# A change to a kernel

A Trainium2 kernel in raw Bass. Each change is traced through the code before it is run; then its result is given, and at the end why.

## The inputs

From the reference program:

~~~python
D_MODEL = 1024
BATCH = 1
SEQ = 256
DEPTH = 2
ROPE_THETA = 10000.0
EPS = 1e-6
LN_EPS = 1e-5
MLA_H = 8
MLA_NOPE = 64
MLA_ROPE = 32
MLA_V = 64
Q_LORA = 256
KV_LORA = 128
ATTN_BLOCK = 128
GDN_H = 4
GDN_DK = 128
GDN_DV = 128
CONV_W = 4
GDN_CHUNK = 64
ML_H = 4
ML_DK = 64
ML_DV = 128
ML_CHUNK = 64
SWA_H = 8
SWA_KV = 2
SWA_D = 64
WINDOW = 128
N_EXPERTS = 64
N_GROUPS = 8
TOPK_GROUPS = 4
TOP_K = 8
D_EXPERT = 256
D_SHARED = 256
ROUTED_SCALE = 2.5
DISPATCH_BLOCK = 128
DN_ALPHA = (2 * DEPTH) ** 0.25
DN_BETA = (8 * DEPTH) ** -0.25
EV_SIZES = (Q_LORA, KV_LORA + MLA_ROPE, GDN_H * GDN_DK, GDN_H * GDN_DK, GDN_H * GDN_DV, GDN_H, GDN_H, GDN_H * GDN_DV)
OD_SIZES = (ML_H * ML_DK, ML_H * ML_DK, ML_H * ML_DV, ML_H, ML_H, ML_H * ML_DV, SWA_H * SWA_D, SWA_KV * SWA_D, SWA_KV * SWA_D)
EV_IN = sum(EV_SIZES)
OD_IN = sum(OD_SIZES)
EV_MIX = MLA_H * MLA_V + GDN_H * GDN_DV
OD_MIX = ML_H * ML_DV + SWA_H * SWA_D
kernel_name = "hybrid_mla_gdn_mlstm_swa_moe_deepnorm"
~~~

The reference program's inputs, by name, type and shape:

~~~text
x: float32 [1, 256, 1024]
positions: int32 [1, 256]
ev_w_in: float32 [1, 1024, 2472]
mla_q_norm: float32 [1, 256]
mla_w_qb: float32 [1, 256, 768]
mla_kv_norm: float32 [1, 128]
mla_w_kvb: float32 [1, 128, 1024]
gdn_conv: float32 [1, 4, 1536]
gdn_a_log: float32 [1, 4]
gdn_dt_bias: float32 [1, 4]
gdn_norm: float32 [1, 128]
ev_w_out: float32 [1, 1024, 1024]
od_w_in: float32 [1, 1024, 2312]
mlstm_b_i: float32 [1, 4]
mlstm_b_f: float32 [1, 4]
mlstm_norm: float32 [1, 512]
swa_sinks: float32 [1, 8]
od_w_out: float32 [1, 1024, 1024]
ln1_g: float32 [2, 1024]
ln1_b: float32 [2, 1024]
router_w: float32 [2, 1024, 64]
router_b: float32 [2, 64]
moe_w_gate: float32 [2, 64, 1024, 256]
moe_w_up: float32 [2, 64, 1024, 256]
moe_w_down: float32 [2, 64, 256, 1024]
shared_w_gate: float32 [2, 1024, 256]
shared_w_up: float32 [2, 1024, 256]
shared_w_down: float32 [2, 256, 1024]
ln2_g: float32 [2, 1024]
ln2_b: float32 [2, 1024]
~~~

## The kernel

This version passes the check below. Parts that the changes do not touch are left out, as marked.

~~~python
from contextlib import ExitStack
import numpy as np
import concourse.bass as bass
from concourse import mybir
F32 = mybir.dt.float32
BF16 = mybir.dt.bfloat16
F32R = mybir.dt.float32r
I32 = mybir.dt.int32
ALU = mybir.AluOpType
ACT = mybir.ActivationFunctionType
AX = mybir.AxisListType
P = 128
D = 1024
S = 256
NT = S // P
KD = D // P
BANK = 512
N_EXP = 64
# ... lines 19 to 22 left out
FE = 256
KF = FE // P
CAPACITY = 32
SLOTS = NT * CAPACITY
PAIRS = N_EXP // 2
MAX_OVER = 64
RESID_OFFSET = 221120
SHARED_OFFSET = 204736
# ... lines 31 to 38 left out
NEG = -1e30
# ... lines 40 to 46 left out
LH, LK, LV = 4, 64, 128
# ... lines 48 to 85 left out
def persistent(ctx, nc):
    def sb(name, shape, dt=F32):
        return ctx.enter_context(nc.sbuf_tensor(name, shape, dt))
    k = named()
    k.x = sb("x_tokens", [P, NT, D])
# ... lines 91 to 93 left out
    k.w_down_both = sb("w_down_ring", [P, 4, KF, D])
    k.w_down = [k.w_down_both[:, i] for i in range(4)]
    k.ln = sb("ln_gain_bias", [P, 2, D])
# ... lines 97 to 107 left out
    k.gate_bias = sb("mlstm_gate_bias", [LH, 2])
    k.ident = sb("identity", [P, P])
    k.ident_bf = sb("identity_bf", [P, P], BF16)
    k.ones = sb("ones", [P, P])
# ... lines 112 to 125 stand in the diff
    nc.vector.memset(k.ones_bf[:], 1.0)
    nc.vector.memset(k.no_later[:], 0.0)
# ... lines 128 to 134 stand in the diff
def constants_gpsimd(nc, k, s, pool):
    step = Chain(pool, s.constants)
    step(nc.gpsimd.iota(k.slot_no[:], [[1, CAPACITY]], base=1, channel_multiplier=0,
                        allow_small_or_imprecise_dtypes=True))
    step(nc.gpsimd.iota(k.pass_no[:], [[1, 1]], base=0, channel_multiplier=1,
                        allow_small_or_imprecise_dtypes=True))
    pool.wait_ge(s.zeros, 1)
    step(nc.gpsimd.affine_select(out=k.ident[:], in_=k.ident[:], pattern=[[-1, P]],
                                 compare_op=ALU.not_equal, fill=1.0, base=0, channel_multiplier=1))
    step(nc.gpsimd.tensor_copy(k.ident_bf[:], k.ident[:]))
    step(nc.gpsimd.affine_select(out=k.before_bf[:], in_=k.ones_bf[:], pattern=[[1, P]],
                                 compare_op=ALU.is_gt, fill=0.0, base=0, channel_multiplier=-1))
    step(nc.gpsimd.affine_select(out=k.earlier8[:], in_=k.earlier8[:], pattern=[[1, GROUPS], [-1, GROUPS]],
                                 compare_op=ALU.is_gt, fill=0.0, base=0, channel_multiplier=0))
    step(nc.gpsimd.affine_select(out=k.upto[:], in_=k.ones[:], pattern=[[1, P]],
                                 compare_op=ALU.is_ge, fill=0.0, base=0, channel_multiplier=-1))
    step(nc.gpsimd.affine_select(out=k.no_later[:, P:2 * P], in_=k.no_later[:, P:2 * P], pattern=[[-1, P]],
                                 compare_op=ALU.is_ge, fill=NEG, base=0, channel_multiplier=1))
    step(nc.gpsimd.affine_select(out=k.no_later_T[:], in_=k.no_later_T[:], pattern=[[1, P]],
                                 compare_op=ALU.is_ge, fill=NEG, base=0, channel_multiplier=-1))
    step(nc.gpsimd.affine_select(out=k.off_strict[:], in_=k.off_strict[:], pattern=[[-1, P]],
                                 compare_op=ALU.is_gt, fill=-NEG, base=0, channel_multiplier=1))
    step(nc.gpsimd.affine_select(out=k.block8[:], in_=k.block8[:], pattern=[[-8, P // 8], [0, 8]],
# ... lines 158 to 168 stand in the diff
                                          ALU.mult, ALU.add)
def statistics(nc, dve, step, w, t, half):
    return nc.vector.bn_stats(w.bn[:, t, half, :], w.resid[:, t, half * BANK:(half + 1) * BANK])
def gain_centred(nc, k, w, t, centre, op):
# ... lines 173 to 178 left out
                total=sb("total", [P, 1]), off_mean=sb("off_mean", [P, 1]), squares=sb("squares", [P, 1]))
EXPERT_SEMAPHORES = dict(
    experts="router gu0 gu1 dn0 dn1 dn_extra",
    moe="mixed variance1 root1 normed1 tables shared_w shared_wd xT_psum xT dve x_high parts logits scores selected places "
# ... lines 183 to 189 stand in the diff
    sp.dma_start(k.w_up[slot][:].rearrange("p a k f -> p (a k f)").unsqueeze(1).unsqueeze(1),
                 d.moe_up[layer, bass.ds(pair, 1), :, bass.ds(which, 1)].rearrange("i p j n -> p i j n")).then_inc(sem, 16)
def load_down(sp, place, d, layer, pair, which, sem):
    sp.dma_start(place.rearrange("p j n -> p (j n)").unsqueeze(1).unsqueeze(1),
# ... lines 194 to 207 left out
def output_and_experts(nc, k, d, layer, x, s, border, chunks, mixer, out=None, fetch_next=None):
    end = STAGE_OFFSET
    def at(name, shape, dt, offset):
        return nc.alloc_sbuf_tensor_at(f"moe{layer}_{name}", shape, dt, offset=offset)
    def sb(name, shape, dt=F32):
        nonlocal end
        place, size = end, int(np.prod(shape[1:])) * (2 if dt is BF16 else 4)
        end += -(-size // 32) * 32
        assert end <= SHARED_OFFSET
        return at(name, shape, dt, place)
    w1 = named(**layer_norm_tiles(lambda n, sh: sb(f"mix_{n}", sh), at("mix_resid", [P, NT, D], F32, RESID_OFFSET)))
    w = named(**layer_norm_tiles(sb, at("resid", [P, NT, D], F32, RESID_OFFSET)))
    x_low = at("x_low", [P, NT, KD, P], F32R, RESID_OFFSET)
    x_high = sb("x_high", [P, NT, KD, P], F32R)
    match = sb("match", [P, NT, 8, CAPACITY], F32R)
    match_bf = sb("match_bf", [P, 8, NT, CAPACITY], BF16)
    quad_gates = sb("quad_gates", [P, NT, 8, 3], BF16)
    xsel = sb("x_selected", [P, KD, 8 * SLOTS])
# ... lines 226 to 232 stand in the diff
    slot_gate = sb("slot_gate", [P, 4])
    hT = at("hT", [P, KF * P], F32, end)
    score = sb("score", [P, NT, N_EXP])
    biased = sb("biased", [P, NT, N_EXP])
# ... lines 237 to 262 left out
    back_i = at("back_i", [P, MAX_OVER, 4], I32, SHARED_OFFSET + 15 * D)
    back = at("back", [P, MAX_OVER, 4], F32, SHARED_OFFSET + 13 * D)
    shifted = at("shifted", [P, NT, 2], F32, SHARED_OFFSET + 14 * D)
    extra_down_both = at("w_down_extra", [P, 2, KF, D], F32, SHARED_OFFSET - 2 * 4 * KF * D)
# ... lines 267 to 277 left out
    def pe_up(slots, i, taken=None):
        for kk in range(KD):
            if taken is not None and kk == KD - 2:
                nc.tensor.wait_ge(s.xsel_a, taken)
            if taken is not None and kk == KD - 1:
# ... lines 283 to 288 left out
    def pe_gather(taken, matched):
        pe_wait = nc.tensor.wait_ge
        pe_wait(s.match, matched)
        for kk in range(KD):
            if kk >= 3:
                pe_wait((s.xsel_a, s.xsel_b)[(kk - 3) % 2], taken + (kk - 3) // 2 + 1)
            for t in range(NT):
                cols = slice(t * 8 * CAPACITY, (t + 1) * 8 * CAPACITY)
                for part in (x_high, x_low):
                    last = nc.tensor.matmul(k.psum[:, gather_bank[kk], cols], part[:, t, kk, :],
                                            match[:, t].rearrange("p e s -> p (e s)"), start=part is x_high, stop=part is x_low)
            last.then_inc((s.gather_a, s.gather_b)[kk % 2], 1)
    def pe_gather_two(bank):
        for c in range(4):
            for t in range(NT):
                cols = slice(c * P + t * 2 * CAPACITY, c * P + (t + 1) * 2 * CAPACITY)
                for part in (x_high, x_low):
                    last = nc.tensor.matmul(k.psum[:, bank, cols], part[:, t, 4 * (bank - 4) + c, :],
                                            match[:, t, 0:2, :].rearrange("p e s -> p (e s)"), start=part is x_high,
                                            stop=part is x_low)
# ... lines 309 to 313 left out
    def pe_slot_gates(pairs=4):
        for j in range(pairs):
            for e in range(2):
                for t in range(NT):
                    own = (e * NT + t) * CAPACITY
                    last = nc.tensor.matmul(k.psum[own:own + CAPACITY, 7, 3 * j:3 * j + 3], match_bf[:, 2 * j + e, t, :],
                                            quad_gates[:, t, 2 * j + e, :], start=True, stop=True)
        return last
    def pe_turn(early=False):
        for j in range(KF):
            last = nc.tensor.transpose(k.psum[:, turn_bank(early), j * P:(j + 1) * P], h[:, j * P:(j + 1) * P], k.ident[:])
        return last
    def pe_turn_match(pairs=4):
        for i in range(pairs):
# ... lines 328 to 339 stand in the diff
            for e in range(2):
                last = nc.tensor.matmul(k.psum[e * SLOTS:(e + 1) * SLOTS, bank, :], hT[:, j * P + e * SLOTS:j * P + (e + 1) * SLOTS],
                                        places[e][:, j, half * BANK:(half + 1) * BANK],
                                        start=j == 0, stop=j == KF - 1)
# ... lines 344 to 347 left out
    def sync(sp):
# ... lines 349 to 355 left out
        sp.dma_start(k.mixT[:].rearrange("p k t -> p (k t)"), d.shared_down[layer]).then_inc(s.shared_wd, 16)
        sp.wait_ge(s.normed1, NT)
        for i, src in enumerate((d.ln2_g, d.ln2_b)):
            sp.dma_start(k.ln[:, i, :], src[layer:layer + 1].to_broadcast([P, D])).then_inc(s.tables, 16)
# ... lines 360 to 373 left out
        with sp.Fori(3, PAIRS // 2) as i:
# ... lines 375 to 379 left out
        with sp.If(n_over > 0):
            sp.wait_ge(s.combined, PAIRS)
            with sp.Fori(0, (n_over + 1) // 2) as i:
                experts = [sp.value_load(k.over_dram[bass.ds(2 * i + j, 1), 0:1], min_val=0,
                                         max_val=N_EXP - 1) for j in range(2)]
                sp.wait_ge(s.combined, i + PAIRS + 2)
# ... lines 386 to 388 left out
        if fetch_next is not None:
            fetch_next(sp)
        if out is not None:
# ... lines 392 to 394 left out
            sp.dma_start(out[P:, 0:BANK], k.x[:, 1, 0:BANK]).then_inc(s.stored, 16)
            sp.wait_ge(s.stored, 48)
    def tensor(pe):
# ... lines 398 to 400 left out
        for t in range(NT):
            mixer.mixed_tile(pe, t)
            for half in range(2):
                output_product(nc, k, t, half, chunks, begin=False).then_inc(s.mixed, 1)
        def turn_x(t):
            pe.wait_ge(s.normed1, t + 1)
            for b in range(2):
                for c in range(4):
                    last = nc.tensor.transpose(k.psum[:, 4 + b, c * P:(c + 1) * P], k.x[:, t, 4 * b + c:D:KD], k.ident[:])
# ... lines 410 to 417 left out
        def shared_up(t, rows):
            for kk in rows:
# ... lines 420 to 432 left out
        last = nc.tensor.matmul(k.psum[0:MAX_OVER, 0, 2 * N_EXP:(2 + NT) * N_EXP], k.ones_bf[:, 0:MAX_OVER], chosen,
                                start=True, stop=True)
# ... lines 435 to 442 left out
        def shared_down(t, half):
            for j in range(KF):
                nc.tensor.matmul(k.psum[:, 2 * t + half, :], shT[:, t, j, :], shared_wd[:, j, half * BANK:(half + 1) * BANK],
                                 start=False, stop=True, skip_group_check=True)
        def first_two_pairs():
# ... lines 448 to 453 left out
            pe_turn(early=True).then_inc(s.turned, 1)
# ... lines 455 to 457 left out
            pe_turn_match().then_inc(s.match_turned, 1)
            pe.wait_ge(s.turned_sb, 1)
# ... lines 460 to 465 left out
                for j in range(KF):
                    last = nc.tensor.transpose(k.psum[:, 6, (t * KF + j) * P:(t * KF + j + 1) * P],
                                               sh[:, t, j * P:(j + 1) * P], k.ident[:])
            last.then_inc(s.shared_hT_psum, 1)
# ... lines 470 to 478 stand in the diff
            pe_down(k.w_down[2:4], 1, 7).then_inc(s.down_b, 1)
            pe.wait_ge(s.shared_hT, 1)
        def pair(q, i, first=False, final=False):
            p, par = 4 * q + i, i % 2
# ... lines 483 to 489 left out
            pe.wait_ge(s.low_a, p)
            pe.wait_ge(s.low_b, p)
            pe.wait_ge(s.matchT, q + 1 if i else q)
            if i == 3 and not final:
                pe_gather(4 * (q + 1), q + 2)
                pe.wait_ge(s.quad_gates, q + 2)
# ... lines 496 to 508 stand in the diff
            if first and i == 2:
                pe.wait_ge(s.shared_wd, 16)
                shared_down(0, 0)
                shared_down(0, 1)
            pe.wait_ge(s.turned_sb, p + 1)
# ... lines 514 to 531 left out
            pair(QUADS - 1, i, final=True)
        pe.wait_ge(s.table_back, 16)
        n_over = pe.value_load(k.over_dram[0:1, 2:3], min_val=0, max_val=MAX_OVER)
        pair(QUADS - 1, 3, final=True)
        shared_down(1, 0)
# ... lines 537 to 551 stand in the diff
                pe_slot_gates(1)
                pe_gather_two(4)
                pe_gather_two(5).then_inc(s.gather_a, 1)
                pe.wait_ge(s.xsel_a, i + 4 * QUADS + 1)
                pe.wait_ge(s.xsel_b, i + 4 * QUADS + 1)
                pe.wait_ge(gu[1], 64 * i + 16 * (PAIRS // 2) + 16 + 64)
                pe_up((2, 3), 0).then_inc(s.up, 1)
                pe.wait_ge(s.h, i + PAIRS + 1)
                pe_turn(early=True)
                pe_turn_match(1).then_inc(s.turned, 1)
                pe.wait_ge(s.turned_sb, 2 * i + PAIRS + 2)
# ... lines 563 to 569 stand in the diff
        mixer.scalar(act)
        act.wait_ge(s.eps, 1)
        nc.scalar.activation(w1.early[:], w1.ln_eps[:], ACT.Sqrt)
        def root1(t):
# ... lines 574 to 576 left out
        def take_xT(t):
            for b in range(2):
                act.wait_ge(s.xT_psum, 2 * t + b + 1)
                nc.scalar.copy(k.xT[:, 4 * b:4 * b + 4, t * P:(t + 1) * P],
                               k.psum[:, 4 + b, :].rearrange("p (c n) -> p c n", c=4)).then_inc(s.xT, 1)
        def high_part(t):
            act.wait_ge(s.normed1, t + 1)
            nc.scalar.copy(x_high[:, t], k.x[:, t, :].rearrange("p (c k) -> p k c", k=KD)).then_inc(s.x_high, 1)
# ... lines 585 to 600 left out
        def take_selected(taken):
            for c in range(KD // 2):
                act.wait_ge(s.gather_a, taken + c + 1)
                nc.scalar.copy(filled(2 * c), gathered(2 * c)).then_inc(s.xsel_a, 1)
        take_selected(0)
        def take_silu(p):
            act.wait_ge(s.up, p + 1)
            nc.scalar.activation(silu[:], up_ps[:, 0:FE], ACT.Silu).then_inc(s.silu, 1)
        def take_turned(p, early=False):
            act.wait_ge(s.turned, p + 1)
# ... lines 611 to 620 stand in the diff
            act.wait_ge(s.down_b, p + 1)
            nc.scalar.copy(high[:, BANK:], last_ps).then_inc(s.high_b, 1)
        def pair(q, i, final=False):
            p = 4 * q + i
# ... lines 625 to 655 left out
        with act.If(n_over > 0):
            with act.Fori(0, (n_over + 1) // 2) as i:
                act.wait_ge(s.gather_a, i + 4 * QUADS + 1)
                for to, of in zip(two_filled(0), two_gathered(4)):
                    last = nc.scalar.copy(to, of)
                last.then_inc(s.xsel_a, 1)
                act.wait_ge(s.up, i + PAIRS + 1)
# ... lines 663 to 671 stand in the diff
        if layer == 0:
            act.wait_ge(border.cleared, 1)
        nc.scalar.activation(w.early[:], w.ln_eps[:], ACT.Sqrt)
        last_root(act, 0)
        if out is not None:
# ... lines 677 to 680 left out
            nc.scalar.activation(w.off_mean[:], w.total[:], ACT.Copy, scale=-1.0 / D).then_inc(s.centred1, 1)
# ... lines 682 to 685 left out
            nc.scalar.activation(w.root[:, 1:2], w.squares[:], ACT.Sqrt, scale=1.0 / D, bias=w.ln_eps[:, 0:1]).then_inc(s.root, 1)
            act.wait_ge(s.normed, 3)
            act.dma_start(out[P:, BANK:], k.x[:, 1, BANK:]).then_inc(s.stored, 16)
# ... lines 689 to 691 left out
    def gpsimd(pool):
# ... lines 693 to 695 left out
        pool.wait_ge(s.gates, 1)
# ... lines 697 to 703 left out
    def vector(dve):
# ... lines 705 to 707 left out
        step = Chain(dve, s.dve)
# ... lines 709 to 757 left out
        def match_matrix(q):
            slot = over(over(k.slot_no[:], 1, 8), 1, NT)
            places = over(place[:, :, bass.ds(8 * q, 8)], 3, CAPACITY)
# ... lines 761 to 781 left out
        nc.vector.tensor_copy(gate_parts[:, :, :, 2], gate[:]).then_inc(s.gates, 1)
# ... lines 783 to 786 left out
        step(nc.vector.tensor_scalar(over1[:], count[:], CAPACITY + 0.5, None, ALU.is_gt))
        for n in range(2, P // CAPACITY):
            step(nc.vector.tensor_scalar(over2[:], count[:], n * CAPACITY + 0.5, None, ALU.is_gt))
# ... lines 790 to 799 left out
        step(nc.vector.tensor_scalar(table[:, 1:2], table[:, 1:2], 1.0, float(CAPACITY), ALU.add, ALU.mult))
# ... lines 801 to 810 left out
        def take_low(p):
            dve.wait_ge(s.high_a, p + 1)
            nc.vector.tensor_tensor(low[:, 0:BANK], k.psum[:, 4, :], high[:, 0:BANK], ALU.subtract).then_inc(s.low_a, 1)
            dve.wait_ge(s.high_b, p + 1)
            nc.vector.tensor_tensor(low[:, BANK:], last_ps, high[:, BANK:], ALU.subtract).then_inc(s.low_b, 1)
        def pair(q, i, final=False):
            p = 4 * q + i
            gated_h(q, i)
            if i == 2 and not final:
                dve.wait_ge(s.match_turned, q + 1)
# ... lines 821 to 845 left out
        with dve.If(n_over > 0):
            nc.vector.tensor_copy(back[:], back_i[:]).then_inc(s.gates, 1)
            dve.wait_ge(s.gates, 2)
            dve.wait_ge(s.combined, PAIRS + 1)
            slot = over(k.slot_no[:], 1, NT)
            with dve.Fori(0, (n_over + 1) // 2) as i:
                experts = [dve.value_load(k.over_dram[bass.ds(2 * i + j, 1), 0:1], min_val=0,
                                          max_val=N_EXP - 1) for j in range(2)]
                dve.wait_ge(s.combined, i + PAIRS + 2)
                for j, e in enumerate(experts):
# ... lines 856 to 859 left out
                    nc.vector.tensor_tensor(match_bf[:, j], slot, over(shifted[:, :, j], 2, CAPACITY), ALU.is_equal)
                    nc.vector.tensor_tensor(match[:, :, j, :], slot, over(shifted[:, :, j], 2, CAPACITY),
# ... lines 862 to 870 left out
                dve.wait_ge(s.silu, i + PAIRS + 1)
# ... lines 872 to 874 left out
                dve.wait_ge(s.high_a, 2 * i + PAIRS + 2)
                nc.vector.tensor_tensor(low[:, 0:BANK], k.psum[:, 4, :], high[:, 0:BANK], ALU.subtract).then_inc(s.low_a, 1)
                nc.vector.tensor_tensor(low[:, BANK:], last_ps, high[:, BANK:], ALU.subtract).then_inc(s.low_a, 1)
        dve.wait_ge(s.tables, 32)
        for half in range(2):
            dve.wait_ge(s.y_ready, half + 1)
# ... lines 881 to 884 left out
        def residual1():
            for half in range(2):
                dve.wait_ge(s.y_ready, 2 + half + 1)
                residual(nc, k, w, 1, half).then_inc(s.resid1, 1)
        if out is not None:
# ... lines 890 to 894 left out
        if out is None:
            for half in range(2):
                dve.wait_ge(s.y_ready, 2 + half + 1)
# ... lines 898 to 907 left out
        if out is None:
            scale_shifted(nc, k, w, 1).then_inc(s.normed, 1)
        else:
            for half in range(2):
                part = slice(half * BANK, (half + 1) * BANK)
# ... lines 913 to 917 left out
EVEN_SEMAPHORES = dict(
    evp="small w1 w2 vec lat_psum lat g_psum tap conv g freq angle sines",
    mla="root normed latT_psum latT q_psum kv_psum q_sb kv_sb q_ready k_ready "
        "qkT_psum qT kT scores masked max probs scaled turned pT mixed done act_ssq",
    gdn="z_psum z vec_gates act_gates gates wide cum_psum cum decay_in decay masks "
# ... lines 923 to 941 left out
        last = nc.tensor.matmul(place, w[:, kk, (c % GH) * P:(c % GH + 1) * P], k.xT[:, kk, :],
                                start=kk == 0, stop=kk == KD - 1)
# ... lines 944 to 947 left out
        last = nc.vector.scalar_tensor_tensor(y, raw[:, i:i + S], e.cols[:, i * G_CHUNKS + c:i * G_CHUNKS + c + 1],
                                              y, ALU.mult, ALU.add)
# ... lines 950 to 954 left out
def even_first_loads(sp, k, d, first):
    xT, w0 = k.xT[:].rearrange("p k t -> p (k t)"), latent_columns(k)
    for quarter, here in enumerate((first.in_0, first.in_1, first.in_2, first.in_3)):
        of = lambda n: slice(quarter * n // 4, (quarter + 1) * n // 4)
# ... lines 959 to 962 left out
def attention_tensor(nc, pe, s, k, a, meanwhile=None):
    for t in range(NT):
# ... lines 965 to 974 left out
        if meanwhile is not None:
            meanwhile(t)
        for half in range(2):
# ... lines 978 to 984 left out
            last.then_inc(s.turned, 1)
        for half in range(2):
# ... lines 987 to 994 left out
            last.then_inc(s.done, 1)
def attention_scalar(nc, act, s, k, a, meanwhile=None):
    for t in range(NT):
        keys = (t + 1) * P
        act.wait_ge(s.max, t + 1)
        for h in range(HEADS):
            nc.scalar.activation(a.pr[:, h, 0:keys], a.pr[:, h, 0:keys], ACT.Exp, bias=a.nb[:, h:h + 1], scale=a.scale,
                                 accum_out=a.den[:, h:h + 1]).then_inc(s.probs, 1)
        if a.sinks is not None:
            act.wait_ge(s.sunk, t + 1)
            nc.scalar.activation(a.sunk[:], a.sunk[:], ACT.Exp).then_inc(s.sink_exp, 1)
        if meanwhile is not None:
            meanwhile(t)
        for half in range(2):
            act.wait_ge(s.turned, 2 * t + half + 1)
            if t:
                act.wait_ge(s.done, half + 1)
            for kt in range(t + 1):
                nc.scalar.copy(a.pT[:, half, kt, :], k.psum[:, 2 * half + kt, :]).then_inc(s.pT, 1)
def attention_vector(nc, dve, step, s, k, a, meanwhile=None):
    for t in range(NT):
        keys = (t + 1) * P
        for b in range(4):
            dve.wait_ge(s.scores, 4 * t + b + 1)
            if t:
                dve.wait_ge(s.turned, 2)
# ... lines 1021 to 1025 left out
        if a.sinks is None:
            nc.vector.tensor_scalar(a.nb[:], a.mx[:], -a.scale, None, ALU.mult).then_inc(s.max, 1)
        else:
            step(nc.vector.scalar_tensor_tensor(a.mx[:], a.mx[:], a.scale, a.sinks[:], ALU.mult, ALU.max))
            nc.vector.tensor_scalar(a.nb[:], a.mx[:], -1.0, None, ALU.mult).then_inc(s.max, 1)
            nc.vector.tensor_tensor(a.sunk[:], a.sinks[:], a.mx[:], ALU.subtract).then_inc(s.sunk, 1)
        for half in range(2):
            hs = slice(4 * half, 4 * half + 4)
            dve.wait_ge(s.probs, 8 * t + 4 * half + 4)
            if a.sinks is not None:
# ... lines 1036 to 1041 left out
        if meanwhile is not None:
            meanwhile(t)
        for half in range(2):
            dve.wait_ge(s.done, 2 * t + half + 1)
# ... lines 1046 to 1057 left out
def log1p_exp_vector(nc, dve, step, done, act_done, before, x, out, w):
    step(nc.vector.scalar_tensor_tensor(w.mag, x, -1.0, x, ALU.mult, ALU.max))
    nc.vector.engine_nop().then_inc(done, 1)
    dve.wait_ge(act_done, before + 1)
    step(nc.vector.tensor_scalar(w.u, w.t, 1.0, None, ALU.add))
    nc.vector.engine_nop().then_inc(done, 1)
# ... lines 1064 to 1072 left out
def log1p_exp_scalar(nc, act, vec_done, done, before, w):
    act.wait_ge(vec_done, 1)
    nc.scalar.activation(w.t, w.mag, ACT.Exp, scale=-1.0).then_inc(done, 1)
    act.wait_ge(vec_done, 2)
    nc.scalar.activation(w.log, w.u, ACT.Ln).then_inc(done, 1)
def even_mixer(nc, k, d, e, first, x, border, s, m, g):
# ... lines 1079 to 1138 left out
    MH, QK, HR = MLA_H, MLA_QK, MLA_R // 2
# ... lines 1140 to 1142 left out
    a = named(pr=qk[:, 0:MH * S].rearrange("p (h c) -> p h c", h=MH), pT=pT, mx=mx, nb=nb, den=den, dinv=dinv,
              scale=float(QK ** -0.5), mask=k.no_later, sinks=None, chunk=0,
# ... lines 1145 to 1151 left out
    bank = lambda b: k.psum[:, b, :]
# ... lines 1153 to 1156 left out
    def sync(sp):
# ... lines 1158 to 1170 left out
        for i, src in enumerate((d.ln1_g, d.ln1_b)):
            sp.dma_start(k.ln[:, i, :], src[0:1].to_broadcast([P, D])).then_inc(k.s_out_w, 16)
        for half, (used, n) in enumerate(((s.g_psum, QK_CHUNKS), (s.g_psum, G_CHUNKS))):
# ... lines 1174 to 1176 left out
    def tensor(pe):
        w0 = latent_columns(k).rearrange("p (k n) -> p k n", k=KD)
        def latents(t, rows):
            for kk in rows:
# ... lines 1181 to 1190 left out
        pe.wait_ge(border.constants, CONSTANT_STEPS)
        def summed_gates():
            pe.wait_ge(g.gates, 1)
# ... lines 1194 to 1228 left out
        for t in range(NT):
# ... lines 1230 to 1236 left out
            for half in range(2):
                last = nc.tensor.matmul(k.psum[:, (6, 2)[t] + half, :], latT[:, 2, t * P:(t + 1) * P],
                                        wkv[:, half * BANK:(half + 1) * BANK], start=True, stop=True)
# ... lines 1240 to 1283 left out
        def pair(t, i):
            tok = slice(t * P, (t + 1) * P)
# ... lines 1286 to 1323 left out
        def mm(t, b, left_t, right):
            for h in range(H):
                cols = slice(h * P, (h + 1) * P)
                last = nc.tensor.matmul(k.psum[:, 4 * t + b, cols], left_t[:, t, cols], right[:, t, cols], start=True, stop=True)
            return last
        def turn(t, b, src):
            for h in range(H):
                cols = slice(h * P, (h + 1) * P)
# ... lines 1332 to 1368 left out
        for h in range(H):
            cols = slice(h * P, (h + 1) * P)
# ... lines 1371 to 1373 left out
        for h in range(H):
            cols = slice(h * P, (h + 1) * P)
# ... lines 1376 to 1378 left out
        output_product(nc, k, 0, 0, ATTENTION, begin=True)
        pe.wait_ge(g.vn, 1)
        for h in range(H):
            cols = slice(h * P, (h + 1) * P)
            last = nc.tensor.matmul(k.psum[:, 2, cols], kg0[:, cols], vn[:, 0, cols], start=True, stop=True)
        last.then_inc(g.step_psum, 1)
        for h in range(H):
            cols = slice(h * P, (h + 1) * P)
            last = nc.tensor.matmul(k.psum[:, 3, cols], AT[:, 0, cols], vn[:, 0, cols], start=True, stop=True)
        last.then_inc(g.step_psum, 1)
        output_product(nc, k, 0, 1, ATTENTION, begin=True)
        pe.wait_ge(g.st, 2)
        for h in range(H):
            cols = slice(h * P, (h + 1) * P)
# ... lines 1393 to 1395 left out
        output_product(nc, k, 1, 0, ATTENTION, begin=True)
# ... lines 1397 to 1411 left out
    def scalar(act):
        act.wait_ge(k.s_gdn_w, 32)
        nc.scalar.activation(ea[:], e.a_log[:], ACT.Exp).then_inc(g.act_gates, 1)
        for t in range(NT):
            act.wait_ge(s.lat_psum, t + 1)
            nc.scalar.copy(e.lat[:, t, :], k.psum[:, 5 + t, 0:EV_LAT + 2 * GH]).then_inc(s.lat, 1)
        act.wait_ge(s.lat, NT)
        nc.scalar.activation(w.tb, beta, ACT.Exp, scale=-1.0).then_inc(g.act_gates, 1)
# ... lines 1420 to 1427 left out
        nc.scalar.activation(root[:, :, 0], ssq[:, :, 0], ACT.Sqrt, bias=k.eps[:, 0:1], scale=1.0 / Q_LORA).then_inc(m.root, 1)
        nc.scalar.activation(root[:, :, 1], ssq[:, :, 1], ACT.Sqrt, bias=k.eps[:, 0:1], scale=1.0 / KV_LORA).then_inc(m.root, 1)
        def raw_chunk(c):
            act.wait_ge(s.g_psum, c + 1)
            nc.scalar.copy(raw[:, c, PAD:], k.psum[:, c % 4, 0:S]).then_inc(s.tap, 1)
# ... lines 1433 to 1435 left out
        def raw_v_chunk(c):
            act.wait_ge(s.g_psum, QK_CHUNKS + c + 1)
            nc.scalar.copy(v_raw[:, c, PAD:], k.psum[:, 4 + c % 2, 0:S]).then_inc(s.tap, 1)
        def take_latents(t):
# ... lines 1440 to 1444 left out
            for half in range(2):
                both = k.psum[:, (6, 2)[t] + half, :].rearrange("p (h c) -> p h c", c=MLA_N + MLA_V)
                nc.scalar.copy(kc[:, t, 4 * half:4 * half + 4, 0:MLA_N], both[:, :, 0:MLA_N]).then_inc(m.kv_sb, 1)
                nc.scalar.copy(mv[:, t, 4 * half:4 * half + 4, :], both[:, :, MLA_N:]).then_inc(m.kv_sb, 1)
# ... lines 1449 to 1451 left out
        nc.scalar.activation(flat(k.cos[:]), flat(turns[:]), ACT.Sin, bias=k.eps[:, 1:2], scale=-1.0).then_inc(s.sines, 1)
        for c in range(1, QK_CHUNKS):
            raw_chunk(c)
            silu_chunk(c - 1)
            if c == 5:
                act.wait_ge(m.latT_psum, 1)
                act.wait_ge(s.small, 32)
                for i in range(2):
                    nc.scalar.activation(latT[:, i, :], k.psum[:, 7, i * S:(i + 1) * S], ACT.Copy,
                                         scale=e.cols[:, n_conv + i:n_conv + i + 1]).then_inc(m.latT, 1)
                nc.scalar.activation(latT[:, 2, :], k.psum[:, 4, 0:S], ACT.Copy,
                                     scale=e.cols[:, n_conv + 2:n_conv + 3]).then_inc(m.latT, 1)
# ... lines 1464 to 1468 left out
        for b in range(4):
            act.wait_ge(m.qkT_psum, b + 1)
            nc.scalar.copy(mqT[:, 2 * b:2 * b + 2, :].rearrange("p h c -> p (h c)"), k.psum[0:QK, b, :]).then_inc(m.qT, 1)
# ... lines 1472 to 1475 left out
        for t in range(NT):
            nc.scalar.activation(D_t[:, t, :], D_t[:, t, :], ACT.Exp).then_inc(g.decay, 1)
            nc.scalar.activation(Dn[:, t, :], Dn[:, t, :], ACT.Exp, scale=-1.0).then_inc(g.decay, 1)
        def meanwhile(t):
            if t == 0:
                act.wait_ge(g.z_psum, 1)
                nc.scalar.copy(e.z[:, 0, :], k.psum[:, 1, :]).then_inc(g.z, 1)
# ... lines 1483 to 1486 left out
        for t in range(NT):
            act.wait_ge(g.nat_psum, t + 1)
            nc.scalar.copy(q[:, t, :], bank(6 + t)).then_inc(g.nat_a, 1)
# ... lines 1490 to 1501 left out
        def take_turned(i, t):
            act.wait_ge(g.T_psum, 3 * t + i + 1)
            nc.scalar.copy((qT, kT, kbT)[i][:, :, t * P:(t + 1) * P], heads(bank((6, 4, 2)[i] + t))).then_inc(g.T_a, 1)
        act.wait_ge(g.z_psum, NT)
        nc.scalar.copy(e.z[:, 1, :], bank(0)).then_inc(g.z, 1)
        take_turned(0, 0)
        take_turned(2, 0)
        for t in range(NT):
            act.wait_ge(g.nat_psum, 4 + t + 1)
            nc.scalar.copy(v[:, t, :], bank((1, 3)[t])).then_inc(g.nat_a, 1)
# ... lines 1512 to 1514 left out
        nc.scalar.copy(qgT1[:], heads(bank(1))).then_inc(g.T_a, 1)
# ... lines 1516 to 1528 left out
        nc.scalar.copy(st[:], bank(2)).then_inc(g.st, 1)
        for t in range(NT):
            act.wait_ge(g.step_psum, (4, 6)[t])
            nc.scalar.copy(o[:, t, :], bank(3 + 4 * t)).then_inc(g.o_sb, 1)
            act.wait_ge(g.ssq, 2 + t + 1)
            nc.scalar.activation(rs[:, 0, t, :], l2[:, 0, t, :], ACT.Sqrt, bias=k.eps[:, 0:1], scale=1.0 / GD).then_inc(g.root, 1)
        for t in range(NT):
            act.wait_ge(g.onT, t + 1)
            nc.scalar.copy(k.mixT[:, 4:8, t * P:(t + 1) * P], heads(bank(4 + t))).then_inc(g.mixed, 1)
    def gpsimd(pool):
# ... lines 1539 to 1545 left out
        pool.wait_ge(g.gates, 1)
# ... lines 1547 to 1549 left out
        pool.wait_ge(m.done, 4)
# ... lines 1551 to 1563 left out
    def vector(dve, step):
        step(nc.vector.memset(raw[:, :, 0:PAD], 0.0))
        step(nc.vector.memset(v_raw[:, :, 0:PAD], 0.0))
        dve.wait_ge(border.constants, CONSTANT_STEPS)
# ... lines 1568 to 1591 left out
        nc.vector.engine_nop().then_inc(g.gates, 1)
# ... lines 1593 to 1722 left out
        last = nc.tensor.matmul(k.psum[:, 2 * t + half, :], k.mixT[:, c, t * P:(t + 1) * P], columns_of(k, 2 + half)[:, c, :],
                                start=begin and c == chunks[0], stop=True, skip_group_check=True)
    return last
def even_shared(ctx, nc, k, w):
    def sb(name, shape, dt=F32):
        return ctx.enter_context(nc.sbuf_tensor(f"ev_{name}", shape, dt))
# ... lines 1729 to 1752 left out
def odd_mixer(nc, k, d, x, moe, border, p, w, m):
# ... lines 1754 to 1768 left out
    rows = {n: take(n, [LH, S]) for n in ("decay", "rest", "stab")}
# ... lines 1770 to 1799 left out
    bank = lambda b: k.psum[:, b, :]
# ... lines 1801 to 1803 left out
    def first_loads(sp):
# ... lines 1805 to 1807 left out
        sp.wait_ge(moe.up, PAIRS - 1)
        sp.dma_start(columns_of(k, 1), win[:, :, OD_SQ:OD_SK]).then_inc(p.sq_w, 16)
        sp.dma_start(columns_of(k, 0), win[:, :, 0:OD_V]).then_inc(p.qk_w, 16)
        sp.wait_ge(moe.down_b, PAIRS - 1)
        sp.dma_start(kv_w[:, :, 0:KV], win[:, :, OD_SK:OD_END]).then_inc(p.kv_w, 16)
        sp.dma_start(kv_w[:, :, KV:KVG], win[:, :, OD_GATES:OD_O]).then_inc(p.kv_w, 16)
    def sync(sp):
        sp.wait_ge(moe.y_ready, 2 * NT)
# ... lines 1816 to 1820 left out
        for i, src in enumerate((d.ln1_g, d.ln1_b)):
            sp.dma_start(k.ln[:, i, :], src[1:2].to_broadcast([P, D])).then_inc(p.out_w, 16)
# ... lines 1823 to 1825 left out
        for half, used in enumerate((w.v_psum, w.o_psum)):
            sp.wait_ge(used, NT)
            sp.dma_start(columns_of(k, 2 + half),
                         d.od_w_out[0][:, half * BANK:(half + 1) * BANK].rearrange("(c p) n -> p c n", p=P)).then_inc(p.out_w, 16)
    def tensor(pe):
# ... lines 1831 to 1878 left out
        def meanwhile(t):
# ... lines 1880 to 1885 left out
            else:
# ... lines 1887 to 1890 left out
                pe.wait_ge(m.rows, 1)
# ... lines 1892 to 1909 left out
        output_product(nc, k, 0, 0, WINDOWED, begin=True)
# ... lines 1911 to 1918 left out
        output_product(nc, k, 0, 1, WINDOWED, begin=True)
        output_product(nc, k, 1, 0, WINDOWED, begin=True)
    def mixed_tile(pe, t):
        def turned(u):
# ... lines 1923 to 1926 left out
            last.then_inc(m.turned, 1)
# ... lines 1928 to 1932 left out
    def scalar(act):
        def take_xT(t):
            for b in range(2):
                act.wait_ge(p.xT_psum, 2 * t + b + 1)
                nc.scalar.copy(k.xT[:, 4 * b:4 * b + 4, t * P:(t + 1) * P], bank(4 + b).rearrange("p (c n) -> p c n", c=4)).then_inc(p.xT, 1)
        def take_kv(t):
            act.wait_ge(p.skv_psum, t + 1)
            kv = k.psum[:, kv_bank[t], 0:KVG]
            nc.scalar.copy(sk_raw[:, t].rearrange("p g c -> p (g c)"), kv[:, 0:KV // 2]).then_inc(p.skv, 1)
            nc.scalar.copy(sv[:, t].rearrange("p g c -> p (g c)"), kv[:, KV // 2:KV]).then_inc(p.skv, 1)
            nc.scalar.copy(nat_gates[:, t, :], kv[:, KV:KVG]).then_inc(p.skv, 1)
        def take_sq(t):
            act.wait_ge(p.sq_psum, t + 1)
            nc.scalar.copy(sq[:, t].rearrange("p h c -> p (h c)"), bank(sq_bank[t])).then_inc(p.sq, 1)
# ... lines 1947 to 1954 left out
        nc.scalar.copy(flat(mqT[:]), bank(2)).then_inc(p.mqT, 1)
# ... lines 1956 to 1961 left out
        for b in range(2):
            act.wait_ge(w.qT_psum, b + 1)
            nc.scalar.copy(flat(qT[:, 2 * b:2 * b + 2, :]), bank(6 + b)).then_inc(w.qT, 2)
        def meanwhile(t):
            for u in range(NT):
                if t == 0:
                    act.wait_ge(w.v_psum, u + 1)
                    nc.scalar.copy(v1[:, u, :, 0:LV], heads(bank(1 + 2 * u))).then_inc(w.v, 1)
# ... lines 1970 to 1975 left out
        nc.scalar.activation(flat(floor[:]), flat(cols[:, NT:, :]), ACT.Exp, scale=-1.0).then_inc(m.floor, 1)
# ... lines 1977 to 1986 left out
        for t in range(NT):
            act.wait_ge(m.ssq, t + 1)
            nc.scalar.activation(root[:, t, :], ssq[:, t, :], ACT.Sqrt, bias=k.eps[:, 0:1], scale=1.0 / LV).then_inc(m.root, 1)
        for t in range(NT):
            act.wait_ge(m.turned, t + 1)
            nc.scalar.copy(k.mixT[:, 0:H, t * P:(t + 1) * P], heads(bank(4 + t))).then_inc(m.mixed, 1)
    def gpsimd(pool):
        pool.wait_ge(moe.y_ready, 2 * NT)
# ... lines 1995 to 1999 left out
        nc.gpsimd.affine_select(out=window[:, 0:P], in_=window[:, 0:P], pattern=[[1, P]],
                                compare_op=ALU.is_gt, fill=NEG, base=0, channel_multiplier=-1).then_inc(p.mask, 1)
        nc.gpsimd.affine_select(out=window[:, P:], in_=window[:, P:], pattern=[[-1, P]],
                                compare_op=ALU.is_ge, fill=NEG, base=0, channel_multiplier=1).then_inc(p.mask, 1)
# ... lines 2004 to 2008 left out
    def vector(dve, step):
        dve.wait_ge(border.cleared, 1)
        step(nc.vector.memset(off[:], 0.0))
        half, own = WD // 2, slice(MLA_R // 2, None)
# ... lines 2013 to 2033 left out
        def meanwhile(t):
            if t == 0:
# ... lines 2036 to 2041 left out
                nc.vector.engine_nop().then_inc(m.rows, 1)
# ... lines 2043 to 2079 left out
    return named(sync=sync, tensor=tensor, mixed_tile=mixed_tile, scalar=scalar, gpsimd=gpsimd, vector=vector, vec=p.vec,
                 first_loads=first_loads, over=lambda sp: sp.wait_ge(m.turned, NT))
# ... lines 2082 to 2129 left out
def laid_out(inputs):
# ... lines 2131 to 2137 left out
    rows = [arrays["gdn_conv"][0].reshape(-1, P), arrays["mla_q_norm"][0].reshape(-1, P), arrays["mla_kv_norm"].reshape(-1, P)]
# ... lines 2139 to 2142 left out
    rows = lambda name, *lead: arrays[name].reshape(*lead, P, KD * FE)
# ... lines 2144 to 2165 left out
~~~

## The check

Each version is built for the chip and then run in the instruction-level simulator with its race detector on. The run must end, and the outputs must be finite and agree with the reference within bounds. A version can fail by a data race, a semaphore race, a deadlock, NaN or inf, wrong values, a read of memory that it has not written, or a refusal by the build. The simulator fills memory that was never written with NaN and refuses most reads of bytes that still belong to an earlier tile. The race detector takes semaphore waits and drains, with what follows from them, as order. Queue order serves between TensorE's matmuls and transposes, except in the row-tile case below; on another engine it does not order a compute instruction's write after an earlier compute instruction's read, whatever the distance. It also counts as data races, when nothing orders them, two engines on one PSUM bank and 32-partition quadrant, reads included; two matmuls from different row tiles of one tiling mode into one bank and quadrant; and two Pool instructions in which different Q7 cores both read or both write the same 16 partitions, the cores being counted from each operand's start partition. A wait on an engine's compute instruction covers its earlier compute instructions. Most reads of SBUF or PSUM bytes last written under another tensor's name are refused, padding included.

## Change 1, to the kernel above

~~~diff
--- before.py
+++ after.py
@@ -112,14 +112,12 @@
     k.ones_bf = sb("ones_bf", [P, P], BF16)
     k.before_bf = sb("before_bf", [P, P], BF16)
     k.slot_no = sb("slot_no", [P, CAPACITY])
-    k.slot_group = sb("slot_group", [P, 2 * NT])
-    k.own_tile = sb("own_tile", [P, NT])
     k.earlier8 = sb("earlier8", [P, GROUPS, GROUPS])
     k.pass_no = sb("pass_no", [MAX_OVER, 1])
     k.psum = ctx.enter_context(nc.psum_tensor("psum", [P, 8, BANK], F32))
     k.over_dram = nc.dram_tensor("overflow_table", [MAX_OVER, 4], I32, kind="Internal").ap()
     return k
-CONSTANT_STEPS = 15
+CONSTANT_STEPS = 12
 def constants_vector(nc, k, s):
     nc.vector.memset(k.ident[:], 0.0)
     nc.vector.memset(k.ones[:], 1.0)
@@ -128,7 +126,6 @@
     nc.vector.memset(k.no_later_T[:], 0.0)
     nc.vector.memset(k.off_strict[:], 0.0)
     nc.vector.memset(k.block8[:], 1.0)
-    nc.vector.memset(k.slot_group[:], 1.0)
     nc.vector.memset(k.eps[:, 0:1], RMS_EPS)
     nc.vector.memset(k.eps[:, 1:2], float(np.pi / 2))
     nc.vector.memset(k.earlier8[:], 1.0).then_inc(s.zeros, 1)
@@ -158,11 +155,6 @@
                                  compare_op=ALU.is_ge, fill=0.0, base=0, channel_multiplier=1))
     step(nc.gpsimd.affine_select(out=k.block8[:], in_=k.block8[:], pattern=[[8, P // 8], [0, 8]],
                                  compare_op=ALU.is_ge, fill=0.0, base=7, channel_multiplier=-1))
-    step(nc.gpsimd.affine_select(out=k.slot_group[:], in_=k.slot_group[:], pattern=[[-CAPACITY, 2 * NT]],
-                                 compare_op=ALU.is_ge, fill=0.0, base=0, channel_multiplier=1))
-    step(nc.gpsimd.affine_select(out=k.slot_group[:], in_=k.slot_group[:], pattern=[[CAPACITY, 2 * NT]],
-                                 compare_op=ALU.is_ge, fill=0.0, base=CAPACITY - 1, channel_multiplier=-1))
-    step(nc.gpsimd.tensor_tensor(k.own_tile[:], k.slot_group[:, 0:NT], k.slot_group[:, NT:], ALU.add))
 def residual(nc, k, w, t, half):
     cols = slice(half * BANK, (half + 1) * BANK)
     return nc.vector.scalar_tensor_tensor(w.resid[:, t, cols], k.x[:, t, cols], ALPHA, k.psum[:, 2 * t + half, :],
@@ -183,7 +175,7 @@
             "table_sb table_dram "
             "table_back shared_up shared_h shared_silu shared_hT_psum shared_hT "
             "match match_bf quad_gates slot_gates gates_read silu h up gather_a gather_b xsel_a xsel_b turned turned_sb "
-            "gates matchT match_turned high_a high_b low_a low_b "
+            "gates matchT half_combined match_turned high_a high_b low_a low_b "
             "down_a down_b combined "
             "y_ready variance root resid1 centred1 act_ln normed stored eps")
 def load_up(sp, k, d, layer, slot, pair, which, sem):
@@ -226,7 +218,7 @@
     shared_w = at("shared_weights", [P, 2, KD, FE], F32, SHARED_OFFSET)
     high = at("out_high", [P, D], F32R, SHARED_OFFSET)
     low = at("out_low", [P, D], F32R, SHARED_OFFSET + 4 * D)
-    matchT = at("matchT", [P, NT, 4, P], F32R, SHARED_OFFSET + 8 * D)
+    matchT = at("matchT", [P, 4, P], F32R, SHARED_OFFSET + 8 * D)
     shared_wd = k.mixT[:].rearrange("p (j c) t -> p j (c t)", j=KF)
     silu = sb("silu", [P, FE])
     h = sb("h", [P, FE])
@@ -328,12 +320,16 @@
             last = nc.tensor.matmul(k.psum[:, 5, i * P:(i + 1) * P], match_bf[:, 2 * i:2 * i + 2].rearrange("p e t s -> p (e t s)"),
                                     k.ident_bf[:], start=True, stop=True)
         return last
-    def pe_combine(i, t, halves=(0, 1), begin=False):
-        for half in halves:
-            for o in (high, low):
-                last = nc.tensor.matmul(k.psum[:, 2 * t + half, :], matchT[:, t, i, :],
-                                        o[:, half * BANK:(half + 1) * BANK], start=begin and o is high, stop=True,
-                                        skip_group_check=True)
+    def pe_combine(i, step, begin=False, done=None):
+        for o in (high, low):
+            for t in range(NT):
+                for half in range(2):
+                    e = half if step == 0 else 1 - half
+                    rows = slice((e * NT + t) * CAPACITY, (e * NT + t + 1) * CAPACITY)
+                    last = nc.tensor.matmul(k.psum[:, 2 * t + half, :], matchT[rows, i, :], o[rows, half * BANK:(half + 1) * BANK],
+                                            start=begin and step == 0 and o is high, stop=True, skip_group_check=True)
+                    if done is not None and o is low:
+                        last.then_inc(done, 1)
         return last
     def pe_down(places, half, bank):
         for j in range(KF):
@@ -470,9 +466,10 @@
             pe.wait_ge(s.matchT, 1)
             pe.wait_ge(s.low_a, 1)
             pe.wait_ge(s.low_b, 1)
-            pe_combine(0, 0, begin=True)
+            pe_combine(0, 0, begin=True).then_inc(s.half_combined, 1)
             pe_turn(early=True).then_inc(s.turned, 1)
-            pe_combine(0, 1, begin=True).then_inc(s.combined, 1)
+            pe.wait_ge(s.half_combined, 1)
+            pe_combine(0, 1).then_inc(s.combined, 1)
             pe.wait_ge(s.turned_sb, 2)
             pe.wait_ge(dn[1], 16)
             pe_down(k.w_down[2:4], 0, 4).then_inc(s.down_a, 1)
@@ -496,13 +493,10 @@
                 pe.wait_ge(s.match_bf, q + 2)
                 pe.wait_ge(s.xsel_b, 4 * q + 7)
                 pe_slot_gates().then_inc(s.slot_gates, 1)
-                pe.wait_ge(s.h, p + 1)
-                pe_turn().then_inc(s.turned, 1)
-                pe_combine(2, 0)
-            else:
-                pe_combine((i - 1) % 4, 0)
-                pe.wait_ge(s.h, p + 1)
-                pe_turn().then_inc(s.turned, 1)
+            pe_combine((i - 1) % 4, 0).then_inc(s.half_combined, 1)
+            pe.wait_ge(s.h, p + 1)
+            pe_turn().then_inc(s.turned, 1)
+            pe.wait_ge(s.half_combined, p)
             pe_combine((i - 1) % 4, 1).then_inc(s.combined, 1)
             if i == 0:
                 pe_turn_match().then_inc(s.match_turned, 1)
@@ -537,15 +531,15 @@
         pe.wait_ge(s.low_a, PAIRS)
         pe.wait_ge(s.low_b, PAIRS)
         with pe.If(n_over < 1):
-            for t in range(NT):
-                if t == 1:
-                    shared_down(1, 1)
-                for half in range(2):
-                    pe_combine(3, t, (half,)).then_inc(s.y_ready, 1)
+            pe_combine(3, 0).then_inc(s.half_combined, 1)
+            shared_down(1, 1)
+            pe.wait_ge(s.half_combined, PAIRS)
+            pe_combine(3, 1, done=s.y_ready)
         with pe.If(n_over > 0):
+            pe_combine(3, 0).then_inc(s.half_combined, 1)
             shared_down(1, 1)
-            for t in range(NT):
-                pe_combine(3, t).then_inc(s.combined, 1)
+            pe.wait_ge(s.half_combined, PAIRS)
+            pe_combine(3, 1).then_inc(s.combined, 2)
             nc.tensor.transpose(k.psum[:, 6, 0:P], k.ident[:], k.ident[:]).then_inc(s.combined, 1)
             with pe.Fori(0, (n_over + 1) // 2) as i:
                 pe.wait_ge(s.match_bf, 2 * i + QUADS + 2)
@@ -563,7 +557,8 @@
                 pe_down(k.w_down[2:4], 0, 4)
                 pe_down(k.w_down[2:4], 1, 7).then_inc(s.down_b, 1)
                 pe.wait_ge(s.low_a, 2 * i + PAIRS + 2)
-                pe_combine(0, 0)
+                pe_combine(0, 0).then_inc(s.half_combined, 1)
+                pe.wait_ge(s.half_combined, i + PAIRS + 1)
                 pe_combine(0, 1).then_inc(s.combined, 1)
             nc.tensor.transpose(k.psum[:, 6, 0:P], k.ident[:], k.ident[:]).then_inc(s.y_ready, 2 * NT)
     def scalar(act):
@@ -611,10 +606,7 @@
             nc.scalar.copy(hT[:], k.psum[:, turn_bank(early), 0:FE]).then_inc(s.turned_sb, 1)
         def take_match(q):
             act.wait_ge(s.match_turned, q + 1)
-            for t in range(NT):
-                last = nc.scalar.activation(matchT[:, t].rearrange("p i n -> p (i n)"), k.psum[:, 5, :], ACT.Copy,
-                                            scale=k.own_tile[:, t:t + 1])
-            last.then_inc(s.matchT, 1)
+            nc.scalar.copy(matchT[:].rearrange("p i n -> p (i n)"), k.psum[:, 5, :]).then_inc(s.matchT, 1)
         def take_high(p):
             act.wait_ge(s.down_a, p + 1)
             nc.scalar.copy(high[:, 0:BANK], k.psum[:, 4, :]).then_inc(s.high_a, 1)
@@ -663,9 +655,7 @@
                 nc.scalar.activation(silu[:], up_ps[:, 0:FE], ACT.Silu).then_inc(s.silu, 1)
                 act.wait_ge(s.turned, i + PAIRS + 1)
                 nc.scalar.copy(hT[:], last_ps[:, 0:FE]).then_inc(s.turned_sb, 1)
-                for t in range(NT):
-                    last = nc.scalar.activation(matchT[:, t, 0, :], k.psum[:, 5, 0:P], ACT.Copy, scale=k.own_tile[:, t:t + 1])
-                last.then_inc(s.turned_sb, 1)
+                nc.scalar.copy(matchT[:, 0, :], k.psum[:, 5, 0:P]).then_inc(s.turned_sb, 1)
                 act.wait_ge(s.down_b, i + PAIRS + 1)
                 nc.scalar.copy(high[:, 0:BANK], k.psum[:, 4, :]).then_inc(s.high_a, 1)
                 nc.scalar.copy(high[:, BANK:], last_ps).then_inc(s.high_a, 1)
~~~

### Trace

1. The diff in order.
- `persistent`: `slot_group` and `own_tile` go, and `CONSTANT_STEPS` drops from 15 to 12.
- `constants_vector` and `constants_gpsimd`: one memset and three Pool steps go.
- Semaphore list: `half_combined` is added.
- `matchT`: shape goes from [P, NT, 4, P] to [P, 4, P], at the same offset.
- `pe_combine(i, step, begin, done)`: now uses 32-row operands and writes banks 0 to 3 in every step.
- `first_two_pairs`, `pair`, both `n_over` branches and the overflow loop: step 0, increment, turn or shared product, wait, step 1.
- `take_match` and its overflow twin: plain copies of bank 5 replace the scaled ones.

2. Is 12 the right count? The remaining `step(` calls are: iota `slot_no` 1, iota `pass_no` 2, `ident` 3, `ident_bf` 4, `before_bf` 5, `earlier8` 6, `upto` 7, `no_later` 8, `no_later_T` 9, `off_strict` 10, `block8` 11 and 12. The waits on `border.constants` ask for `CONSTANT_STEPS` = 12, so they are met by the last step. The `zeros` increment stays on the `earlier8` memset. The printed uses of `own_tile` were the two scaled activations, both gone.

3. Layout of `matchT`. Size per partition is 4·128·4 = 2048 bytes from SHARED_OFFSET + 8192, ending at + 10240. `shifted`, `back` and `back_i` start at + 13·1024 and above, so nothing new overlaps. The readers `matchT[rows, i, :]` and the writers `matchT[:]` and `matchT[:, 0, :]` agree in shape. The full copy is 4·128 = 512 columns against bank 5's 512.

4. Does dropping the mask keep the values? `pe_turn_match` uses `"p e t s -> p (e t s)"` as stationary operand, so PSUM partition e·64 + t·32 + s holds tile t's one-hot row. `own_tile[:, t]` was group t plus group 2+t, which is partitions 32t..32t+31 and 64+32t..64+32t+31. The new rows start at (e·2+t)·32: 0 and 64 for t=0, 32 and 96 for t=1. These are the same rows. `pe_down` writes `e * SLOTS` with SLOTS = 64, so `high` and `low` share that order. For half 0, step 0 takes e=0 and step 1 takes e=1; for half 1 the reverse. Each (t, half) thus gets both experts once, for high and for low.

5. Operand legality. Stationary [32,128] and moving [32,512] are both F32R in SBUF, and both start at the same partition, 0/32/64/96. The Trainium skill's TensorE page allows row positions at exactly these starts. The output is 128 partitions by 512 fp32, one bank.

6. Row tiles within one step. With r = 2e+t, step 0 gives bank 0 r0, bank 1 r2, bank 2 r1, bank 3 r3. Step 1 gives bank 0 r2, bank 1 r0, bank 2 r3, bank 3 r1. Inside a step each bank sees one row tile, for high and then low, so queue order holds there. Neighbouring matmuls from different row tiles are in different banks.

7. Between step 0 and step 1 the row tile of each bank changes. The skill's PSUM page warns that row tiles of one mode colliding in a bank raise an error, so a wait or an explicit drain is required. Step 0's last matmul increments `half_combined`, and a wait on it covers the earlier ones.
- First: increment to 1, wait 1.
- `pair(0,2)`: p=2, increment to 2, wait 2.
- Middle, p=16: increment to 16, wait 16.
- p=31: increment to 31, wait 31.
- Tail: increment to 32, wait PAIRS = 32.
- Overflow i=0: increment to 33, wait 33; i=1: 34 and 34.

Each wait needs exactly the newest increment, and all increments come from the same queue before it, so it neither passes early nor blocks.

8. Between step 1 of one pair and step 0 of the next, bank 0 goes from r2 to r0, and no wait on `combined` stands there. Is anything ordering it? At p, PE does `pe.wait_ge(s.low_a, p)`. The p-th `low_a` follows `dve.wait_ge(s.high_a, p)`, which follows ACT's `act.wait_ge(s.down_a, p)`. That `down_a` is put on the down product of pair p-1, which PE issues after the step 1 of pair p-2. For p=2: `combined` step 1 of pair 0, then `pe_down(..., 0, 4).then_inc(s.down_a, 1)`, count 2, then `high_a` 2, then `low_a` 2, then PE. The chain orders the banks. At the tail, `pe.wait_ge(s.low_a, PAIRS)` does the same for pair 30.

9. The same question in the overflow loop. PE waits `low_a` ≥ 2i+34. DVE adds two per trip onto 32, so at i=0 it needs both. They follow `high_a` 2i+34, after `down_b` i+33, which PE raises after all prior combines, the tail's step 1 and the previous trip's included. Ordered.

10. Full-height matmuls into the same banks: `shared_down(0, *)` at p=2, `shared_down(1, 0)`, and `shared_down(1, 1)` right after the tail's step 0. They have K=128, so they are not row tiles of the 32-row mode. The check's rule names different row tiles of one tiling mode, and queue order serves the rest. The following step 1 is fenced against step 0 by the wait.

11. Accumulation bits. `start=begin and step == 0 and o is high` is true once per bank, with 128 output partitions, so all four quadrants are cleared. Low, step 1 and later pairs accumulate. `begin` is passed only in `first_two_pairs`, and `shared_down` runs later with `start=False`. Banks 2 and 3 are now started before `pe_turn(early=True)` instead of after. Could the turn, or a reader, use them? No wait stood between those calls, so any earlier reader's fence is unchanged. The overflow twin copies the early turn from `last_ps`, the target of `pe_down(..., 1, 7)`, so the early turn is bank 7.

12. In `pair`, step 0 writes banks 2 and 3 before the `s.h` wait. Their content is only the running sum, read after `y_ready`, so no reader is overtaken. For i=3 the gather and slot gates keep their waits.

13. Overwrites of `matchT`. At i=0, step 1 with slice 3 of the old quad precedes `pe_turn_match().then_inc(s.match_turned, 1)`, and ACT waits `match_turned` q+1 before its copy. The next readers wait `s.matchT` q+1. In overflow, ACT's copy follows `turned`, raised after the previous trip's combine. `high` and `low` are rewritten only after `down_a`/`down_b`, issued behind step 1.

14. Counts for the others. `combined`: 1 from pair 0, plus 30 for p=2..31, is 31; the tail adds 2, giving 33, and the transpose makes 34. The waits PAIRS = 32, PAIRS+1 = 33 and i+PAIRS+2 = 34 hold as before. `y_ready` in the no-overflow branch rises on the low matmuls in the order banks 0, 1, 2, 3. DVE reads bank `half` at `half + 1`, and no later matmul touches that bank.

15. The new semaphore name is in the string with spaces on both sides. The total against the 256 on the core, of which some are reserved, cannot be formed, since other lists are left out.

16. Weighing. No fault was found in values, counts, order or space. The riskiest access is step 0 of the next pair entering a bank last written by another row tile; `pe.wait_ge(s.low_a, p)` closes it through `high_a` and `down_a`. The residue is how full-height matmuls beside row tiles are judged, and the unseen semaphore total. The forecast is a pass.

Verdict before the run: it passes the check (chance of passing: 85 in 100).

### Result

The version passed the check. It also gave the right result on a Trainium2 chip.

## Why change 1 passed

A near version failed with a data race:

~~~text
PsumBankConflict: PSUM bank conflict (core 0): DVE READ(psum) and the earlier PE WRITE(psum) both use PSUM bank 1, partitions 0-31, and nothing orders them: the earlier instruction is PE instruction #2359 and engine DVE is only synchronized with PE instructions through #2358.
Prior Instruction I-2346 :  PE Matmult out=[dt.float32@psum_set+512:[[4096, 128], [1, 512]]] in=[dt.float32r@moe0_out_low_192_set+512:[[1024, 32], [1, 512]], dt.float32r@moe0_matchT_193_set+384:[[512, 32], [1, 128]]] start_tensor_calc=False stop_tensor_calc=True tile_size=(32, 128) tile_position=(0, 0)  update:S[moe_y_ready]++1
[cut]
~~~

From that version to this one:

~~~diff
--- before.py
+++ after.py
@@ -323,10 +323,9 @@
     def pe_combine(i, step, begin=False, done=None):
         for o in (high, low):
-            for half in range(2):
-                for t in range(NT):
+            for t in range(NT):
+                for half in range(2):
                     e = half if step == 0 else 1 - half
                     rows = slice((e * NT + t) * CAPACITY, (e * NT + t + 1) * CAPACITY)
-                    bank = (half, 2 + half)[t]
-                    last = nc.tensor.matmul(k.psum[:, bank, :], matchT[rows, i, :], o[rows, half * BANK:(half + 1) * BANK],
+                    last = nc.tensor.matmul(k.psum[:, 2 * t + half, :], matchT[rows, i, :], o[rows, half * BANK:(half + 1) * BANK],
                                             start=begin and step == 0 and o is high, stop=True, skip_group_check=True)
                     if done is not None and o is low:
~~~

The kernel holds because each low matmul of `pe_combine(3, 1, done=s.y_ready)` raises the semaphore for the bank the reader takes next. With `for t in range(NT):` outside `for half in range(2):`, the low matmuls write `2 * t + half` = 0, 1, 2, 3 in that order. DVE waits `s.y_ready` at `half + 1`, then at `2 + half + 1`, so counts 1 to 4 stand for banks 0 to 3.

The near version put `half` outside, giving banks 0, 2, 1, 3. Count 2 then meant bank 2, while DVE went on to bank 1. The message fits: DVE is synchronized only through PE #2358, and the prior write #2359 goes to `psum_set+512`, bank 1, with `update:S[moe_y_ready]++1`. Its `tile_position=(0, 0)` is step 1, half 1, tile 0. The DVE instruction is not named; likely it is the residual of half 1. The rule, two engines on one bank and quadrant unordered, stands in the check, the message and the PSUM page.

The other risk is a bank changing row tile. `pe.wait_ge(s.half_combined, ...)` orders step 0 before step 1, and `pe.wait_ge(s.low_a, p)` orders the next pair's step 0 through `high_a` and `down_a`. Removing either wait: not run.

The trace in hindsight. The forecast was right. Step 14 decided it: `y_ready` rises in the order banks 0, 1, 2, 3 and DVE reads each at its own count. Steps 6 to 9 recount correctly: row tiles 0, 2, 1, 3, then 2, 0, 3, 1; `half_combined` 1, 2, 16, 31, 32, 33. One detail is false: step 1 lists a turn or shared product between the two steps for the overflow loop too, where `pe.wait_ge(s.half_combined, i + PAIRS + 1)` follows step 0 directly; nothing later rests on it. Step 16 ranked the row-tile change between pairs as riskiest; the failure shown lay in step 14's order instead. Step 11 rested on left-out lines for the earlier readers of banks 2 and 3, and inferred the early turn's bank 7; step 15 left the semaphore total open. Step 16's doubt about full-height matmuls beside row tiles, and those two, are settled for this program by the simulator pass and the separate chip result.

To carry over. When a loop raises a counting semaphore once per PSUM bank, write out the bank order that the loop nest gives and match each count to the bank its reader opens. Where row tiles of one tiling mode swap banks between passes, also find the wait or explicit drain between passes.
